# A change to a kernel

A Trainium2 kernel in Tile for eight cores. Each change is traced through the code before it is run; then its result is given, and at the end why.

## The inputs

From the reference program:

~~~python
D_MODEL = 1024
BATCH = 1
SEQ = 512
DEPTH = 1
HEAD_DIM = 64
N_HEADS = D_MODEL // HEAD_DIM
SB_HEADS = N_HEADS // 4
SWA_HEADS = N_HEADS // 2
SWA_KV_HEADS = SWA_HEADS // 4
MOBA_HEADS = N_HEADS - SB_HEADS - SWA_HEADS
SB_W = SB_HEADS * HEAD_DIM
SWA_W = SWA_HEADS * HEAD_DIM
SWA_KV_W = SWA_KV_HEADS * HEAD_DIM
MOBA_W = MOBA_HEADS * HEAD_DIM
MIX_W = SB_W + SWA_W + MOBA_W
IN_W = 3 * SB_W + SWA_W + 2 * SWA_KV_W + 3 * MOBA_W
Q_BLOCK = 128
WINDOW = 128
MOBA_BLOCK = 256
MOBA_TOPK = 3
NUM_BUCKETS = 32
MAX_DISTANCE = 128
BIAS_HEADS = SWA_HEADS + MOBA_HEADS
N_EXPERTS = 32
TOP_K = 4
D_FF = D_MODEL
SWIGLU_LIMIT = 7.0
SWIGLU_ALPHA = 1.702
MOE_BLOCK = 256
EPS = 1e-6
NEG = -1e30
kernel_name = "hymba_style_sb_swa_moba_moe_trunk"
_drawn_inputs = setup_float32
def setup_float32(seed: int = 0) -> dict:
    key = jax.random.key(0)
    ks = jax.random.split(key, 20)
    f32 = jnp.float32
    nrm = lambda k, shape, s: jax.random.normal(k, shape, f32) * s
    return {
        "x": nrm(ks[0], (BATCH, SEQ, D_MODEL), 1.0),
        "c": nrm(ks[1], (BATCH, D_MODEL), 1.0),
        "w_in": nrm(ks[2], (DEPTH, D_MODEL, IN_W), D_MODEL ** -0.5),
        "w_out": nrm(ks[3], (DEPTH, MIX_W, D_MODEL), MIX_W ** -0.5),
        "g_norm_mix": 1.0 + nrm(ks[4], (DEPTH, D_MODEL), 0.1),
        "g_norm_ffn": 1.0 + nrm(ks[5], (DEPTH, D_MODEL), 0.1),
        "g_group": 1.0 + nrm(ks[6], (DEPTH, MIX_W), 0.1),
        "w_mod": nrm(ks[7], (DEPTH, D_MODEL, 6 * D_MODEL), 0.5 * D_MODEL ** -0.5),
        "b_mod": nrm(ks[8], (DEPTH, 6 * D_MODEL), 0.02),
        "swa_sinks": nrm(ks[9], (DEPTH, SWA_HEADS), 1.0),
        "rel_bias": nrm(ks[10], (NUM_BUCKETS, BIAS_HEADS), 0.5),
        "w_router": nrm(ks[11], (DEPTH, D_MODEL, N_EXPERTS), D_MODEL ** -0.5),
        "b_router": nrm(ks[12], (DEPTH, N_EXPERTS), 0.01),
        "w_gate_up": nrm(ks[13], (DEPTH, N_EXPERTS, D_MODEL, 2 * D_FF), D_MODEL ** -0.5),
        "b_gate_up": nrm(ks[14], (DEPTH, N_EXPERTS, 2 * D_FF), 0.02),
        "w_down": nrm(ks[15], (DEPTH, N_EXPERTS, D_FF, D_MODEL), D_FF ** -0.5),
        "b_down": nrm(ks[16], (DEPTH, N_EXPERTS, D_MODEL), 0.02),
        "g_final": 1.0 + nrm(ks[17], (D_MODEL,), 0.1),
    }
def setup_float32(seed=0):
    import zlib
    import numpy as np
    out = dict(_drawn_inputs(seed))
    spreads = {}
    factors = {'swa_sinks': 4.415, 'b_router': 5.638, 'b_gate_up': 8.0, 'b_down': 8.0}
    for name, (base, spread) in spreads.items():
        noise = np.random.default_rng([zlib.crc32(name.encode()), seed]).standard_normal(out[name].shape)
        drawn = base * np.exp(spread * noise) if base else spread * noise
        out[name] = __import__('jax').numpy.asarray(drawn.astype(out[name].dtype))
    for name, factor in factors.items():
        out[name] = (out[name] * factor).astype(out[name].dtype)
    return out
def setup_inputs():
    return {k: jnp.asarray(v).astype(jnp.bfloat16) for k, v in setup_float32(0).items()}
~~~

## The kernel

This version passes the check below. Parts that the changes do not touch are left out, as marked.

~~~python
import math
import ml_dtypes
import numpy as np
import concourse.bass as bass
from concourse import mybir
from concourse.kernels.custom_comms.mesh import (
    tile_mesh_allgather_device,
    tile_mesh_alltoall_device,
)
BF = mybir.dt.bfloat16
F32 = mybir.dt.float32
I32 = mybir.dt.int32
AF = mybir.ActivationFunctionType
ALU = mybir.AluOpType
AX = mybir.AxisListType
C3 = ("core_a", "core_b", "hbm")
GROUPS = [list(range(8))]
NEGV = -1e30
EPS = 1e-6
P = 128
CAP = 96
JCAP = 72
N0 = 11
N1 = 6
def input_shard_spec():
    return {
        "c": (None, C3),
        "w_mod": (None, C3, None),
        "w_out": (None, None, "hbm"),
        "g_norm_ffn": (None, "hbm"),
        "g_final": ("hbm",),
        "swa_sinks": (None, C3),
    }
def _bucket(n):
    n = np.maximum(n, 0)
    nf = np.maximum(n, 1).astype(np.float32)
    large = 16 + (np.log(nf / np.float32(16)) / np.float32(math.log(8.0)) * np.float32(16)).astype(np.int32)
    return np.where(n < 16, n, np.minimum(large, 31))
def _bias_select():
    out = np.zeros((8, 33, 1152), np.float32)
    for pid in range(8):
        h = pid % 2
        for m in range(384):
            d = 255 - m
            if 0 <= d < 128:
                out[pid, _bucket(np.array(d)), m] = 1.0
            else:
                out[pid, 32, m] = NEGV
        for m in range(768):
            d = 510 + h - m
            if d >= 0:
                out[pid, _bucket(np.array(d)), 384 + m] = 1.0
            else:
                out[pid, 32, 384 + m] = NEGV
    return out
def _sb_mask():
    out = np.zeros((8, P, 768), np.float32)
    p = np.arange(P)[:, None]
    for pid in range(8):
        h = pid % 2
        i = np.arange(256)[None, :]
        for kb in range(2):
            out[pid, :, kb * 256:(kb + 1) * 256] = np.where(128 * kb + p < 2 * i + h, 0.0, NEGV)
        i = np.arange(128, 256)[None, :]
        for kb in range(2, 4):
            o = 512 + (kb - 2) * 128
            out[pid, :, o:o + 128] = np.where(128 * kb + p < 2 * i + h, 0.0, NEGV)
    return out
def _consts():
    k = np.arange(P)[:, None]
    m = np.arange(P)[None, :]
    cols = [
        (k == m),
        (k + m == P - 1),
        -(k >= m).astype(np.float32),
        (k < m),
        np.broadcast_to(m, (P, P)),
    ]
    return np.concatenate([np.asarray(c, np.float32) for c in cols], axis=1)
def kernel(tc, ins, outs):
    nc = tc.nc
    out = outs[0]
    bf = ml_dtypes.bfloat16
    pid = nc.partition_id()
    hd = pid // 2
    hh = pid % 2
    par = pid // 4
    csel = nc.inline_tensor(np.stack([np.tile(np.array([1.0 - (r % 2), r % 2, r, 0.0]), (P, 1)) for r in range(8)]).astype(np.float32), name="csel")
    cbias = nc.inline_tensor(_bias_select().astype(bf), name="cbias")
    cmask = nc.inline_tensor(_sb_mask().astype(bf), name="cmask")
    cov = nc.inline_tensor(np.concatenate([np.arange(32)[:, None], np.zeros((32, 2)), np.eye(32), np.tile(CAP + JCAP * np.arange(6), (32, 1)), np.tile(8 * np.arange(4), (32, 1))], 1).astype(np.float32), name="cov")
    cmat = nc.inline_tensor(_consts().astype(bf), name="cmat")
    scr = nc.dram_tensor("bias_scratch", [1, 1152], BF)
    def dep(a, b):
        tc.add_manual_dep(a.ins, b.ins.name, mybir.DependencyInfo(mybir.DependencyClass.Sync, mybir.DependencyReason.DATA), reason="dma throttle")
    def rsq(dst, src):
        nc.gpsimd.tensor_scalar(out=dst, in0=src, scalar1=EPS, scalar2=None, op0=ALU.add)
        nc.gpsimd.tensor_tensor(out=dst, in0=dst, in1=mhalf[:] if len(dst.shape) == 2 else mhalf[:].unsqueeze(2).to_broadcast([P, 4, 2]), op=ALU.pow)
# ... lines 99 to 102 left out
    def wload(dst, src, after=None):
# ... lines 104 to 111 left out
        for _ in range(2):
# ... lines 113 to 119 left out
    with es:
        cst = es.enter_context(tc.sbuf_pool(name="cst", bufs=1))
        w01 = es.enter_context(tc.sbuf_pool(name="w01", bufs=2))
        cm = cst.tile([P, 5 * P], BF, name="cm")
        ident, anti, ntri, stri, iota = [cm[:, i * P:(i + 1) * P] for i in range(5)]
        cones = cst.tile([P, 2 * P + 2], BF, name="cones")
# ... lines 126 to 128 left out
        wz = cst.tile([P, 512], BF, name="wz")
        nc.gpsimd.memset(wz[:], 0.0)
        def warm(dst, n, lhs=None, rhs=None, after=None):
            for _ in range(n):
                w_ = tc.keep_in_program_order(nc.tensor.matmul(dst, lhsT=wz[:, 0:P] if lhs is None else lhs, rhs=wz[:] if rhs is None else rhs, start=True, stop=True))
                if after is not None:
                    dep(w_, after)
                    after = None
        hsel = cst.tile([P, 4], F32, name="hsel")
        x2 = cst.tile([P, 512], F32, name="x2")
        gfin = cst.tile([P, 512], BF, name="gfin")
        modT = cst.tile([P, 48], F32, name="modT")
        rb = cst.tile([P, 32], F32, name="rb")
        bT = cst.tile([P, 96], F32, name="bT")
        covt = cst.tile([32, 45], F32, name="covt")
        u_all = cst.tile([P, 8, 512], BF, name="u_all")
        r_all = cst.tile([P, 8, 34], F32, name="r_all")
        halfm = cst.tile([P, 16], F32, name="halfm")
# ... lines 147 to 149 left out
        def release(n, after=None):
            for _ in range(min(n, len(pend))):
                wload(*pend.pop(0), after)
                after = None
        def load_expert(idx, pool, halves=False, lazy=False):
            put = (lambda d_, s_: pend.append((d_, s_))) if lazy else wload
            sg = ins["w_gate_up"][0, bass.ds(idx, 1)].rearrange("e (k p) f -> p (e k) f", p=P)
            sd = ins["w_down"][0, bass.ds(idx, 1)].rearrange("e (k p) f -> p (e k) f", p=P)
            gu = [[None, None], [None, None]]
            dn = [None, None]
            for hf in range(2):
                for which in range(2):
                    w = pool.tile([P, 8, 512], BF, name=f"gu{hf}{which}")
                    for k in (0, 4):
                        put(w[:, k:k + 4, :], sg[:, k:k + 4, which * 1024 + hf * 512:which * 1024 + hf * 512 + 512])
                    gu[hf][which] = w
            for hf in range(2):
                w = pool.tile([P, 8, 512], BF, name=f"dn{hf}")
                for k in (0, 4):
# ... lines 169 to 172 left out
                    put(w[:, k:k + 4, :], sd[:, k:k + 4, hf * 512:hf * 512 + 512])
                dn[hf] = w
            return gu, dn
        es4 = es.enter_context(contextlib.ExitStack())
        with tc.sbuf_pool(name="att", bufs=1) as at, tc.psum_pool(name="psA", bufs=1) as ps, contextlib.ExitStack() as es3, contextlib.ExitStack() as es2:
            def bank(tag, dt=F32):
                return ps.tile([P, 512 if dt == F32 else 1024], dt, name=tag, bufs={"z": 2, "s": 4, "t": 2}[tag])
            er = es2.enter_context(tc.sbuf_pool(name="early", bufs=1))
            ct = er.tile([P, 1], BF, name="ct")
            nc.sync.dma_start(out=ct[:], in_=ins["c"][0].rearrange("(p o) -> p o", o=1))
            wmod = er.tile([P, 6144], BF, name="wmod")
            nc.sync.dma_start(out=wmod[:, 0:2048], in_=ins["w_mod"][0][:, 0:2048])
            nc.sync.dma_start(out=cm[:, 0:P], in_=cmat[:, 0:P])
            vec = er.tile([60, P], BF, name="vec")
# ... lines 187 to 189 left out
            xt = er.tile([P, 4, 1024], BF, name="xt")
# ... lines 191 to 193 left out
            tcol = at.tile([33, 2], BF, name="tcol")
# ... lines 195 to 197 left out
            cb = er.tile([33, 1152], BF, name="cb")
            nc.sync.dma_start(out=cb[:], in_=cbias[bass.ds(pid, 1)].rearrange("a p t -> (a p) t"))
            win = er.tile([P, 8, 576], BF, name="win")
# ... lines 201 to 205 left out
            cact = at.tile([P, 1], BF, name="cact")
            nc.scalar.activation(cact[:], ct[:], AF.Silu)
            tc.keep_in_program_order(nc.scalar.preload_act_table_set("natural_log_exp_and_others"))
            vecT = at.tile([P, 60], F32, name="vecT")
            bmodT = vecT[:, 0:48]
            def mod_mine(c0, c1, tag, keep=False):
                n = c1 - c0
                pm = bank("t")
                for j in range(n):
                    m_ = nc.tensor.matmul(pm[:, j:j + 1], lhsT=wmod[:, (c0 + j) * P:(c0 + j + 1) * P], rhs=cact[:], start=True, stop=True)
                    if keep and j == 0:
                        tc.keep_in_program_order(m_)
                mine = at.tile([P, n], F32, name=f"mine{tag}")
                cp = nc.vector.tensor_copy(mine[:], pm[:, 0:n])
                allm = at.tile([P, 8, n], F32, name=f"allm{tag}")
                tile_mesh_allgather_device(tc, allm[:], mine[:], "R p f -> S p R f", replica_groups=GROUPS)
                return cp, allm
            _, alla = mod_mine(0, 16, "a")
# ... lines 224 to 229 left out
            A1 = at.tile([P, 8], F32, name="A1")
            a1i = nc.vector.scalar_tensor_tensor(out=A1[:], in0=modT[:, 8:16], scalar=1.0, in1=vecT[:, 48:56], op0=ALU.add, op1=ALU.mult)
            ssq = at.tile([P, 4], F32, name="ssq")
            xn = xt
            junk = er.tile([P, 1024], BF, name="junk")
            junk2 = er.tile([P, 1024], BF, name="junk2")
            rstd = at.tile([P, 4], F32, name="rstd")
            epsb = cst.tile([P, 1], F32, name="epsb")
            nc.vector.memset(epsb[:], EPS)
            mhalf = cst.tile([P, 4], F32, name="mhalf")
            nc.vector.memset(mhalf[:], -0.5)
            hT = er.tile([P, 8, 512], BF, name="hT")
# ... lines 242 to 262 left out
            vrow = er.tile([1, 1152], BF, name="vrow")
# ... lines 264 to 267 left out
            ggrow = er.tile([16, 64], BF, name="ggrow")
# ... lines 269 to 271 left out
            nmsb = at.tile([P, 768], BF, name="nmsb")
            nc.sync.dma_start(out=nmsb[:], in_=cmask[bass.ds(pid, 1)].rearrange("a p t -> (a p) t"))
            sinkc = at.tile([P, 1], BF, name="sinkc")
            nc.sync.dma_start(out=sinkc[:], in_=ins["swa_sinks"][0:1, 0:1].to_broadcast([P, 1]))
            tc.keep_in_program_order(nc.sync.dma_start(out=scr[:, :], in_=vrow[:]))
            bsw = at.tile([P, 256], BF, name="bsw")
            bmb = at.tile([P, 768], BF, name="bmb")
            scf = scr[:, :]
            def hankel(off, step, n):
                return bass.AP(tensor=scf.tensor, offset=off, ap=[[step, P], [1, n]])
            wo = at.tile([P, 8, 512], BF, name="wo")
# ... lines 283 to 286 left out
            xres = at.tile([P, 512], BF, name="xres")
            small.append((xres[:], ins["x"][0].rearrange("(t p) d -> t p d", p=P)[bass.ds(hd, 1), :, bass.ds(hh * 512, 512)].rearrange("a p d -> (a p) d")))
            wr = at.tile([P, 8, 32], BF, name="wr")
            small.append((wr[:], ins["w_router"][0].rearrange("(k p) e -> p k e", p=P)))
            wrh = at.tile([P, 4, 32], BF, name="wrh")
            small.append((wrh[:], ins["w_router"][0].rearrange("(a k p) e -> a p k e", p=P, k=4)[bass.ds(hh, 1)].rearrange("a p k e -> (a p) k e")))
            brb = at.tile([P, 32], BF, name="brb")
            small.append((brb[:], ins["b_router"][0:1, :].to_broadcast([P, 32])))
            small.append((gfin[:], ins["g_final"][:].unsqueeze(0).to_broadcast([P, 512])))
            bgu = at.tile([96, P], BF, name="bgu")
# ... lines 297 to 310 left out
            recv = at.tile([P, 8, P], BF, name="recv")
            qs = at.tile([P, 256], BF, name="qs")
            kk = at.tile([P, 512], BF, name="kk")
            qw = at.tile([64, 512], BF, name="qw")
            kw = at.tile([64, 512], BF, name="kw")
            v = at.tile([P, 4, 192], BF, name="v")
            def projT(c0, rhs, n):
                pp = bank("s")
                for o in range(0, n, 256):
                    for k in range(8):
                        nc.tensor.matmul(pp[:, o:o + 256], lhsT=win[:, k, c0:c0 + P], rhs=rhs(k, o), start=k == 0, stop=k == 7)
                return pp
# ... lines 323 to 330 left out
            sinkc32 = at.tile([P, 1], F32, name="sinkc32")
# ... lines 332 to 335 left out
            half = at.tile([P, 32], F32, name="half")
            nc.gpsimd.tensor_scalar(out=half[:], in0=modT[:, 16:48], scalar1=hsel[:, 0:1], scalar2=None, op0=ALU.mult)
            half2 = at.tile([P, 32], F32, name="half2")
            nc.gpsimd.tensor_scalar(out=half2[:], in0=modT[:, 16:48], scalar1=hsel[:, 1:2], scalar2=None, op0=ALU.mult)
            hv, hv2 = [a[:].rearrange("p (q h k) -> p q h k", h=2, k=4) for a in (half, half2)]
            nc.gpsimd.tensor_tensor(out=halfm[:].rearrange("p (q k) -> p q k", k=4), in0=hv[:, :, 0], in1=hv2[:, :, 1], op=ALU.add)
            A2h = at.tile([P, 4], F32, name="A2h")
# ... lines 343 to 345 left out
            for n_, col in enumerate((gt1h, A2h[:])):
                dg = at.tile([P, 4, P], BF, name=f"dg{n_}")
# ... lines 348 to 350 left out
            shb = at.tile([P, 8], BF, name="shb")
# ... lines 352 to 362 left out
            ggT = at.tile([P, 8], F32, name="ggT")
# ... lines 364 to 385 left out
            es2.close()
            w2 = es4.enter_context(tc.sbuf_pool(name="w2", bufs=1, side="right", reuse_waits="tile"))
            lt = es3.enter_context(tc.sbuf_pool(name="late", bufs=1))
            ea = lt.tile([P, 768], F32, name="ea")
            sp = lt.tile([P, 768], BF, name="sp")
            nmx = lt.tile([P, 8], F32, name="nmx")
            mx = lt.tile([P, 4], F32, name="mx")
            sm = lt.tile([P, 8], F32, name="sm")
            es_ = lt.tile([P, 4], F32, name="es_")
# ... lines 395 to 398 left out
            pm = lt.tile([P, 768], BF, name="pm")
# ... lines 400 to 409 left out
            pw = lt.tile([P, 4, 256], BF, name="pw")
# ... lines 411 to 425 left out
            aT = lt.tile([P, 768], BF, name="aT")
            nc.scalar.activation(aT[:, 0:512], za[:, :], AF.Exp)
            nc.scalar.activation(aT[:, 512:768], zb[:, 0:256], AF.Exp)
            gt1b = lt.tile([P, 512], BF, name="gt1b")
            A2b = lt.tile([P, 512], F32, name="A2b")
# ... lines 431 to 439 left out
            pmT = lt.tile([P, 6, P], BF, name="pmT")
# ... lines 441 to 444 left out
            pwT = lt.tile([P, 8, P], BF, name="pwT")
# ... lines 446 to 450 left out
            src = lt.tile([P, 8, P], BF, name="src")
            srcv = src[:].rearrange("p (t d) f -> p d t f", d=2)
            def to_src(dst, s):
                nc.vector.tensor_copy(dst[:, 0], s)
                nc.vector.tensor_copy(dst[:, 1], dst[:, 0])
# ... lines 456 to 476 left out
            rrow = lt.tile([1, 64], BF, name="rrow")
# ... lines 478 to 491 left out
            for j in range(4):
                wg_ = nc.vector.tensor_tensor(out=wo[:, 2 * j:2 * j + 2, :], in0=wo[:, 2 * j:2 * j + 2, :], in1=gt1b[:].unsqueeze(1).to_broadcast([P, 2, 512]), op=ALU.mult)
                dep(wg_, src_i)
            release(N1, src_i)
            tile_mesh_alltoall_device(tc, recv[:], src[:], replica_groups=GROUPS)
            sq = lt.tile([P, 4, 256], BF, name="pw")[:].rearrange("p a b -> p (a b)").rearrange("p (a b) -> p a b", b=P)
            mg = lt.tile([P, 8, P], BF, name="pwT")
# ... lines 499 to 504 left out
            def lhs(a, g, j):
                return a[64:128, j, :] if g == 2 else a[0:64, 4 * g + j, :]
# ... lines 507 to 513 left out
            rs = lt.tile([P, 4], F32, name="rs")
# ... lines 515 to 525 left out
            pay = lt.tile([P, 512], BF, name="pay")
            payf = lt.tile([P, 34], F32, name="payf")
            uT = lt.tile([P, 768], BF, name="sp")
            ujunk = lt.tile([P, 768], BF, name="aT")
            nc.vector.tensor_tensor(out=pay[:, 0:512], in0=x2[:], in1=A2b[:], op=ALU.mult)
            tile_mesh_allgather_device(tc, u_all[:], pay[:], "R p f -> S p R f", replica_groups=GROUPS, stream="half0")
            nc.scalar.activation(ujunk[:, 0:512], x2[:], AF.Square, accum_out=payf[:, 32:33])
            nc.vector.memset(payf[:, 33:34], 0.0)
# ... lines 534 to 540 left out
            pay_i = nc.vector.tensor_copy(payf[:, 0:32], pl[:, 0:32])
            tile_mesh_allgather_device(tc, r_all[:], payf[:], "R p f -> S p R f", replica_groups=GROUPS, stream="half1")
            gate = lt.tile([P, 1], F32, name="gate")
            gate_i = tc.keep_in_program_order(nc.gpsimd.memset(gate[:], 0.0))
            release(24, gate_i)
        moe = es.enter_context(tc.sbuf_pool(name="moe", bufs=1, reuse_waits="tile"))
        psm = es.enter_context(tc.psum_pool(name="psM", bufs=2))
        wt[2] = load_expert(pid * 4 + 2, w2)
        wt[3] = load_expert(pid * 4 + 3, w01)
        ufv = r_all[:].rearrange("p (t d) f -> p t d f", d=2)
        tiny = lambda n, name, dt=F32: moe.tile([P] + list(n), dt, name=name)
# ... lines 552 to 556 left out
        L = tiny([4, 32], "L")
        nc.vector.tensor_tensor(out=L[:], in0=lg[:, :, 0:32], in1=rst2[:].unsqueeze(2).to_broadcast([P, 4, 32]), op=ALU.mult)
        nc.vector.tensor_tensor(out=L[:], in0=L[:], in1=rb[:].unsqueeze(1).to_broadcast([P, 4, 32]), op=ALU.add)
        m8 = tiny([4, 8], "m8")
        for t in range(4):
            nc.vector.max(out=m8[:, t, :], in_=L[:, t, :])
        mk = tiny([1, 4, 32], "mk", BF)
        nc.vector.tensor_tensor(out=mk[:, 0], in0=L[:], in1=m8[:, :, 3:4].to_broadcast([P, 4, 32]), op=ALU.is_ge)
        warm(psm.tile([P, 512], F32, name="gu", bufs=4)[:, :], 9, rhs=u_all[:, 7, :])
        pp = psm.tile([P, 512], F32, name="g")
        nc.tensor.matmul(pp[:, 0:128], lhsT=stri, rhs=mk[:, 0].rearrange("p a b -> p (a b)"), start=True, stop=False, skip_group_check=True)
        for t in range(3):
            nc.tensor.matmul(pp[:, (t + 1) * 32:128], lhsT=ones, rhs=mk[:, 0, t:t + 1, :].to_broadcast([P, 3 - t, 32]), start=False, stop=t == 2, skip_group_check=True)
        posp = tiny([4, 32], "posp")
        nc.vector.scalar_tensor_tensor(out=posp[:], in0=pp[:, 0:128].rearrange("p (a b) -> p a b", a=4), scalar=1.0, in1=mk[:, 0], op0=ALU.add, op1=ALU.mult)
        poso = tiny([4, 4], "poso")
        nc.vector.tensor_scalar(out=poso[:], in0=posp[:, :, bass.ds(pid * 4, 4)], scalar1=-1.0, scalar2=None, op0=ALU.add)
        ex = tiny([4, 40], "ex")
        nc.vector.tensor_tensor(out=ex[:, :, 0:32], in0=L[:], in1=m8[:, :, 0:1].to_broadcast([P, 4, 32]), op=ALU.subtract)
        nc.vector.tensor_tensor(out=ex[:, :, 32:40], in0=m8[:], in1=m8[:, :, 0:1].to_broadcast([P, 4, 8]), op=ALU.subtract)
        nc.scalar.activation(ex[:], ex[:], AF.Exp)
        tc.keep_in_program_order(nc.scalar.preload_act_table_set("sigmoid_and_others"))
        wsum = tiny([4], "wsum")
        nc.vector.tensor_reduce(out=wsum[:], in_=ex[:, :, 32:36], axis=AX.X, op=ALU.add)
        nc.vector.reciprocal(wsum[:], wsum[:])
        wts = tiny([4, 32], "wts")
        nc.vector.tensor_tensor(out=wts[:], in0=ex[:, :, 0:32], in1=wsum[:].unsqueeze(2).to_broadcast([P, 4, 32]), op=ALU.mult)
        wtso = tiny([4, 4], "wtso")
        nc.vector.tensor_copy(wtso[:], wts[:, :, bass.ds(pid * 4, 4)])
        ow4 = tiny([4, 4 * CAP], "ow4", BF)
        yT4 = tiny([8, 4 * CAP], "yT4", BF)
        def mm4(pairs, rhs, cap, n, loop):
            if loop:
                with tc.For_i(0, 4) as i4:
                    for pg, wf in pairs:
                        for k in range(n):
                            nc.tensor.matmul(pg[:, bass.ds(i4 * cap, cap)], lhsT=wf(k, bass.ds(i4 * P, P)), rhs=rhs(k), start=k == 0, stop=k == n - 1, skip_group_check=True)
                return
            for pg, wf in pairs:
                for i4 in range(4):
                    for k in range(n):
                        nc.tensor.matmul(pg[:, i4 * cap:(i4 + 1) * cap], lhsT=wf(k, slice(i4 * P, (i4 + 1) * P)), rhs=rhs(k), start=k == 0, stop=k == n - 1, skip_group_check=True)
        def v4(pg, cap):
            return pg[:, 0:4 * cap].rearrange("p (a b) -> p a b", a=4)
        def stage_a(pos, w, sfx="", pool=moe, cap=CAP, ow=None):
            oh = pool.tile([P, 4, cap], BF, name="oh" + sfx, bufs=2 if not sfx else 1)
            if ow is None:
                ow = pool.tile([P, 4, cap], BF, name="ow" + sfx, bufs=1)
            for t in range(4):
                nc.vector.tensor_scalar(out=oh[:, t, :], in0=iota[:, 0:cap], scalar1=pos[t], scalar2=rst2[:, t:t + 1], op0=ALU.is_equal, op1=ALU.mult)
            for t in range(4):
                nc.vector.tensor_scalar(out=ow[:, t, :], in0=iota[:, 0:cap], scalar1=pos[t], scalar2=w[t], op0=ALU.is_equal, op1=ALU.mult)
            xT = pool.tile([P, 8, cap], BF, name="xT" + sfx, bufs=2 if not sfx else 1)
            for hf in range(2):
                pgt = psm.tile([P, 512], F32, name="g")
                mm4([(pgt, lambda t, sl, hf=hf: u_all[:, 2 * t + hf, sl])], lambda t: oh[:, t, :], cap, 4, sfx == "x")
                pg = v4(pgt, cap)
                if hf == 0:
                    for d4 in range(4):
                        nc.scalar.activation(xT[:, d4, :], pg[:, d4, :], AF.Identity, bias=modT[:, 24 + d4:25 + d4])
                else:
                    nc.vector.tensor_tensor(out=xT[:, 4:8, :], in0=pg, in1=modT[:, 28:32].unsqueeze(2).to_broadcast([P, 4, cap]), op=ALU.add)
            return xT, ow
        def stage_b(xT, groups, sfx="", pool=moe, cap=CAP):
            g = pool.tile([P, 8, cap], BF, name="gt" + sfx, bufs=2 if not sfx else 1)
            u = pool.tile([P, 8, cap], BF, name="ut" + sfx, bufs=1)
            sg = pool.tile([P, 8, cap], BF, name="sg" + sfx, bufs=1)
            for hf, (wg, wu, b1, b2) in enumerate(groups):
                hs = slice(hf * 4, hf * 4 + 4)
                pgs = {}
                if sfx == "x":
                    pgs = [psm.tile([P, 512], F32, name="gu", bufs=4) for _ in range(2)]
                    mm4([(p_, lambda k, sl, w=w: w[:, k, sl]) for p_, w in zip(pgs, (wg, wu))], lambda k: xT[:, k, :], cap, 8, True)
                for n_, (dst, w, b) in enumerate(((g, wg, b1), (u, wu, b2))):
                    if sfx == "x":
                        pg = pgs[n_]
                    else:
                        pg = psm.tile([P, 512], F32, name="gu", bufs=4)
                        mm4([(pg, lambda k, sl, w=w: w[:, k, sl])], lambda k: xT[:, k, :], cap, 8, False)
                    nc.vector.tensor_tensor(out=dst[:, hs], in0=v4(pg, cap), in1=b.unsqueeze(2).to_broadcast([P, 4, cap]), op=ALU.add)
                    if dst is g:
                        nc.vector.tensor_scalar(out=g[:, hs], in0=g[:, hs], scalar1=7.0, scalar2=None, op0=ALU.min)
                        nc.scalar.activation(sg[:, hs], g[:, hs], AF.Sigmoid, scale=1.702)
                        nc.vector.tensor_tensor(out=g[:, hs], in0=g[:, hs], in1=sg[:, hs], op=ALU.mult)
                nc.vector.tensor_scalar(out=u[:, hs], in0=u[:, hs], scalar1=8.0, scalar2=-6.0, op0=ALU.min, op1=ALU.max)
                nc.vector.tensor_tensor(out=g[:, hs], in0=u[:, hs], in1=g[:, hs], op=ALU.mult)
            return g
        def stage_c(g, dn, b2, yT):
            for hf in range(2):
                py = psm.tile([P, 4, CAP], F32, name="gu", bufs=4)
                for d4 in range(4):
                    for f in range(8):
                        nc.tensor.matmul(py[:, d4, :], lhsT=dn[hf][:, f, d4 * P:(d4 + 1) * P], rhs=g[:, f, :], start=f == 0, stop=f == 7, skip_group_check=True)
                for d4 in range(4):
                    d = hf * 4 + d4
                    if hf == 0:
                        nc.scalar.activation(yT[:, d, :], py[:, d4, :], AF.Identity, bias=b2[:, d:d + 1], scale=modT[:, 40 + d:41 + d])
                    else:
                        nc.vector.tensor_scalar(out=yT[:, d, :], in0=py[:, d4, :], scalar1=modT[:, 40 + d:41 + d], scalar2=b2[:, d:d + 1], op0=ALU.mult, op1=ALU.add)
        def stage_d(s):
            cs = slice(s * P, (s + 1) * P)
            owT = moe.tile([P, 512], BF, name=f"owT{s}")
            y = moe.tile([P, 1024], BF, name=f"y{s}")
            pt = psm.tile([P, 1024], BF, name="g")
            for t in range(4):
                nc.tensor.transpose(pt[:, t * P:(t + 1) * P], ow4[:, t, cs], ident)
            nc.vector.tensor_copy(owT[:], pt[:, 0:512])
            pt = psm.tile([P, 1024], BF, name="y")
            for d in range(8):
                nc.tensor.transpose(pt[:, d * P:(d + 1) * P], yT4[:, d, cs], ident)
            nc.scalar.copy(y[:], pt[:, :])
            return owT, y
        def part(ow_y, d8):
            return ow_y[0][:, (d8 // 2) * P:(d8 // 2 + 1) * P], ow_y[1][:, (d8 % 2) * 512:(d8 % 2) * 512 + 512]
        col = lambda ap, e: [ap[:, t, e:e + 1] for t in range(4)]
        bg = lambda e: bT[:, e * 16:(e + 1) * 16]
        bg2 = tiny([4, 8], "bg2")
        nc.gpsimd.tensor_tensor(out=bg2[:], in0=bT[:, 64:96].rearrange("p (e d) -> p e d", d=8), in1=modT[:, 40:48].unsqueeze(1).to_broadcast([P, 4, 8]), op=ALU.mult)
        bdn = lambda e: bg2[:, e]
        tiles = {}
        sl4 = lambda i: slice(i * CAP, (i + 1) * CAP)
        tiles[0] = stage_a(col(poso, 0), col(wtso, 0), ow=ow4[:, :, sl4(0)])
        po = psm.tile([P, 512], F32, name="y")
        for t in range(4):
            nc.tensor.matmul(po[0:32, 0:1], lhsT=mk[:, 0, t, :], rhs=ones[:, 0:1], start=t == 0, stop=t == 3)
        over = moe.tile([32, 6], F32, name="over")
        nc.vector.tensor_tensor(out=over[:], in0=covt[:, 35:41], in1=po[0:32, 0:1].to_broadcast([32, 6]), op=ALU.is_lt)
        nov = moe.tile([32, 1], F32, name="nov")
        nc.vector.tensor_reduce(out=nov[:], in_=over[:], axis=AX.X, op=ALU.add)
        novb = moe.tile([32, 1], BF, name="novb")
        nc.vector.tensor_copy(novb[:], nov[:])
        po = psm.tile([P, 512], F32, name="y")
        nc.tensor.matmul(po[0:32, 0:1], lhsT=stri[0:32, 0:32], rhs=novb[:], start=True, stop=True)
        nc.tensor.matmul(po[:, 1:2], lhsT=ones[0:32, :], rhs=novb[:], start=True, stop=True)
        jstart = moe.tile([32, 1], F32, name="jstart")
        nc.vector.tensor_copy(jstart[:], po[0:32, 0:1])
        rnd = moe.tile([1, 6], F32, name="rnd")
        nc.vector.tensor_tensor(out=rnd[:, 0:4], in0=covt[0:1, 41:45], in1=po[0:1, 1:2].to_broadcast([1, 4]), op=ALU.is_lt)
        nc.vector.tensor_reduce(out=rnd[:, 5:6], in_=rnd[:, 0:4], axis=AX.X, op=ALU.add)
        nrnd = moe.tile([1, 1], I32, name="nrnd")
        nc.vector.tensor_copy(nrnd[:], rnd[:, 5:6])
        jcur = moe.tile([32, 1], F32, name="jcur")
        nc.vector.tensor_copy(jcur[:], hsel[0:32, 2:3])
        def groups(gu, b):
            return [(gu[hf][0], gu[hf][1], b[:, hf * 4:hf * 4 + 4], b[:, 8 + hf * 4:12 + hf * 4]) for hf in range(2)]
        def job(pool, sfx):
            t32 = lambda n, name, dt=F32: pool.tile([32, n], dt, name=name + sfx)
            pt_ = lambda n, name, dt=F32: pool.tile([P] + list(n), dt, name=name + sfx)
            d = t32(1, "jd")
            nc.vector.tensor_tensor(out=d[:], in0=jcur[:], in1=jstart[:], op=ALU.subtract)
            s1 = t32(1, "js")
            nc.vector.tensor_tensor(out=s1[:], in0=d[:], in1=nov[:], op=ALU.is_lt)
            sel = t32(1, "jsel")
            nc.vector.scalar_tensor_tensor(out=sel[:], in0=d[:], scalar=0.0, in1=s1[:], op0=ALU.is_ge, op1=ALU.mult)
            selb = t32(P, "jselb", BF)
            nc.vector.tensor_copy(selb[:], sel[:].to_broadcast([32, P]))
            rhs = t32(35, "jrhs", BF)
            nc.vector.tensor_copy(rhs[:], covt[:, 0:35])
            nc.vector.tensor_copy(rhs[:, 1:2], d[:])
            pj = psm.tile([P, 512], F32, name="y")
            nc.tensor.matmul(pj[:, 0:35], lhsT=selb[:], rhs=rhs[:], start=True, stop=True)
            jv = pt_([35], "jv")
            nc.vector.tensor_copy(jv[:], pj[:, 0:35])
            je = pool.tile([1, 1], I32, name="je" + sfx)
            nc.vector.tensor_copy(je[:], jv[0:1, 0:1])
            ereg = nc.values_load(je[0:1, 0:1], engines=[mybir.EngineType.SP, mybir.EngineType.Pool], min_val=0, max_val=31, skip_runtime_bounds_check_because="the index of one of 32 experts")
            bj = pool.tile([24, P], BF, name="bj" + sfx)
            nc.gpsimd.dma_start(out=bj[0:16, :], in_=ins["b_gate_up"][0, bass.ds(ereg, 1)].rearrange("e (a b) -> (e a) b", b=P))
            nc.gpsimd.dma_start(out=bj[16:24, :], in_=ins["b_down"][0, bass.ds(ereg, 1)].rearrange("e (a b) -> (e a) b", b=P))
            gu, dn = load_expert(ereg, w01, halves=True)
            sl = jv[:, 3:35].unsqueeze(1).to_broadcast([P, 4, 32])
            tmp = pt_([4, 32], "jtmp")
            jp = pt_([4], "jp")
            jw = pt_([4], "jw")
            off = pt_([1], "joff")
            nc.vector.tensor_scalar(out=off[:], in0=jv[:, 1:2], scalar1=-float(JCAP), scalar2=-float(CAP) - 1.0, op0=ALU.mult, op1=ALU.add)
            nc.vector.tensor_tensor(out=tmp[:], in0=posp[:], in1=sl, op=ALU.mult)
            nc.vector.tensor_reduce(out=jp[:], in_=tmp[:], axis=AX.X, op=ALU.add)
            nc.vector.tensor_scalar(out=jp[:], in0=jp[:], scalar1=off[:], scalar2=None, op0=ALU.add)
            nc.vector.tensor_tensor(out=tmp[:], in0=wts[:], in1=sl, op=ALU.mult)
            nc.vector.tensor_reduce(out=jw[:], in_=tmp[:], axis=AX.X, op=ALU.add)
            pb = psm.tile([P, 1024], BF, name="y")
            nc.tensor.transpose(pb[:, 0:24], bj[:], ident[0:24, 0:24])
            bjT = pt_([24], "bjT")
            nc.vector.tensor_copy(bjT[:, 0:8], pb[:, 0:8])
            nc.vector.tensor_scalar(out=bjT[:, 8:16], in0=pb[:, 8:16], scalar1=1.0, scalar2=None, op0=ALU.add)
            nc.vector.tensor_tensor(out=bjT[:, 16:24], in0=pb[:, 16:24], in1=modT[:, 40:48], op=ALU.mult)
            c1 = lambda ap: [ap[:, t:t + 1] for t in range(4)]
            return c1(jp), c1(jw), groups(gu, bjT[:, 0:16]), dn, bjT
        def job_down(g, ow, dn, bjT, sfx, pool):
            owT = pool.tile([JCAP, 512], BF, name="owTj" + sfx)
            pt = psm.tile([P, 1024], BF, name="g")
            for t in range(4):
                nc.tensor.transpose(pt[0:JCAP, t * P:(t + 1) * P], ow[:, t, :], ident)
            nc.vector.tensor_copy(owT[:], pt[0:JCAP, 0:512])
            ys = []
            for c in range(2):
                yT = pool.tile([P, 4, JCAP], BF, name=f"yTj{c}" + sfx)
                y = pool.tile([JCAP, 512], BF, name=f"yj{c}" + sfx)
                py = psm.tile([P, 512], F32, name="gu", bufs=4)[:, 0:4 * JCAP].rearrange("p (a b) -> p a b", a=4)
                ds_ = [hf * 4 + c * 2 + i for hf in range(2) for i in range(2)]
                for n_, d in enumerate(ds_):
                    for f in range(8):
                        nc.tensor.matmul(py[:, n_, 0:JCAP], lhsT=dn[c][:, f, n_ * P:(n_ + 1) * P], rhs=g[:, f, :], start=f == 0, stop=f == 7, skip_group_check=True)
                for n_, d in enumerate(ds_):
                    if n_ % 2 == 0:
                        nc.scalar.activation(yT[:, n_, :], py[:, n_, 0:JCAP], AF.Identity, bias=bjT[:, 16 + d:17 + d], scale=modT[:, 40 + d:41 + d])
                    else:
                        nc.vector.tensor_scalar(out=yT[:, n_, :], in0=py[:, n_, 0:JCAP], scalar1=modT[:, 40 + d:41 + d], scalar2=bjT[:, 16 + d:17 + d], op0=ALU.mult, op1=ALU.add)
                ys.append((yT, y))
            for c in range(2):
                yT, y = ys[c]
                pt = psm.tile([P, 1024], BF, name="y")
                for n_ in range(4):
                    nc.tensor.transpose(pt[0:JCAP, n_ * P:(n_ + 1) * P], yT[:, n_, :], ident)
                if c == 0:
                    nc.vector.tensor_copy(y[:], pt[0:JCAP, 0:512])
                else:
                    nc.scalar.copy(y[:], pt[0:JCAP, 0:512])
            return owT, ys[0][1], ys[1][1]
        def round_down(g, ow, dn, bjT, pool):
            owT = pool.tile([JCAP, 512], BF, name="owTjx")
            y = pool.tile([JCAP, 1024], BF, name="yjx")
            yT = pool.tile([P, 8, JCAP], BF, name="yTjx")
            pt = psm.tile([P, 1024], BF, name="g")
            for t in range(4):
                nc.tensor.transpose(pt[0:JCAP, t * P:(t + 1) * P], ow[:, t, :], ident)
            nc.vector.tensor_copy(owT[:], pt[0:JCAP, 0:512])
            pys = [psm.tile([P, 512], F32, name="gu", bufs=4) for _ in range(2)]
            mm4([(p_, lambda f, sl, w=w: w[:, f, sl]) for p_, w in zip(pys, dn)], lambda f: g[:, f, :], JCAP, 8, True)
            for d in range(8):
                nc.vector.tensor_scalar(out=yT[:, d, :], in0=v4(pys[d // 2 % 2], JCAP)[:, d // 4 * 2 + d % 2, :], scalar1=modT[:, 40 + d:41 + d], scalar2=bjT[:, 16 + d:17 + d], op0=ALU.mult, op1=ALU.add)
            pt = psm.tile([P, 1024], BF, name="y")
            for d in range(8):
                nc.tensor.transpose(pt[0:JCAP, d * P:(d + 1) * P], yT[:, d, :], ident)
            nc.vector.tensor_copy(y[:], pt[0:JCAP, :])
            return owT, y
        def job_part(o, c, d8):
            return o[0][:, (d8 // 2) * P:(d8 // 2 + 1) * P], o[1 + c][:, (d8 % 2) * 256:(d8 % 2) * 256 + 256]
        act, oy = {}, {}
        for i in range(4):
            gu, dn = wt[i]
            act[i] = stage_b(tiles[i][0], groups(gu, bg(i)))
            if i == 0:
                jobp = job(moe, "")
            if i < 3:
                tiles[i + 1] = stage_a(col(poso, i + 1), col(wtso, i + 1), ow=ow4[:, :, sl4(i + 1)])
            else:
                tiles[4] = stage_a(jobp[0], jobp[1], "j", moe, JCAP)
            if i > 1:
                oy[i - 2] = stage_d(i - 2)
            stage_c(act[i], dn, bdn(i), yT4[:, :, sl4(i)])
            if i == 2:
                es4.close()
                fp = es.enter_context(tc.sbuf_pool(name="fin", bufs=1, side="right", reuse_waits="tile"))
                tiny = lambda n, name, dt=F32: fp.tile([P] + list(n), dt, name=name)
                acc = tiny([8, 512], "acc", BF)
        oy[2] = stage_d(2)
        for d8 in range(8):
            pc = psm.tile([P, 512], F32, name="g" if d8 % 2 else "y")
            for e in range(3):
                l, r_ = part(oy[e], d8)
                nc.tensor.matmul(pc[:, :], lhsT=l, rhs=r_, start=e == 0, stop=e == 2)
            if d8 % 2:
                nc.scalar.copy(acc[:, d8, :], pc[:, :])
            else:
                nc.vector.tensor_copy(acc[:, d8, :], pc[:, :])
        gj = stage_b(tiles[4][0], jobp[2], "j", moe, JCAP)
        nr = nc.values_load(nrnd[0:1, 0:1], min_val=0, max_val=4, skip_runtime_bounds_check_because="2048 assignments fill at most 21 jobs, eight a round")
        with tc.If(nr > 1):
            with tc.For_i(1, nr):
                nc.vector.tensor_scalar(out=jcur[:], in0=jcur[:], scalar1=8.0, scalar2=None, op0=ALU.add)
                jp, jw, grp, dn, bj_ = job(fp, "x")
                xT, ow = stage_a(jp, jw, "x", fp, JCAP)
                o = round_down(stage_b(xT, grp, "x", fp, JCAP), ow, dn, bj_, fp)
                for d8 in range(8):
                    pc = psm.tile([P, 512], F32, name="g")
                    l, r_ = part(o, d8)
                    nc.tensor.matmul(pc[:, :], lhsT=l, rhs=r_, start=True, stop=True)
                    nc.vector.tensor_tensor(out=acc[:, d8, :], in0=acc[:, d8, :], in1=pc[:, :], op=ALU.add)
        rcv = tiny([8, 512], "rcv", BF)
        tile_mesh_alltoall_device(tc, rcv[:], acc[:], replica_groups=GROUPS)
        oj = job_down(gj, tiles[4][1], jobp[3], jobp[4], "", moe)
        accj = [tiny([8, 256], f"accj{c}", BF) for c in range(2)]
        rcvj = [tiny([8, 256], f"rcvj{c}", BF) for c in range(2)]
        for c in range(2):
            for d4 in range(4):
                pc = psm.tile([P, 512], F32, name="g" if d4 % 2 else "y")
                for h in range(2):
                    l, r_ = job_part(oj, c, 2 * d4 + h)
                    nc.tensor.matmul(pc[:, h * 256:(h + 1) * 256], lhsT=l, rhs=r_, start=True, stop=True)
                dst = accj[c][:, 2 * d4:2 * d4 + 2, :].rearrange("p a b -> p (a b)")
                if d4 % 2:
                    nc.scalar.copy(dst, pc[:, :])
                else:
                    nc.vector.tensor_copy(dst, pc[:, :])
        for c in range(2):
            tile_mesh_alltoall_device(tc, rcvj[c][:], accj[c][:], replica_groups=GROUPS, stream=f"half{c}")
        pf = [psm.tile([P, 512], F32, name="gu", bufs=4) for _ in range(2)]
        for c in range(2):
            for r in range(8):
                nc.tensor.matmul(pf[c][:, 0:256], lhsT=ident, rhs=rcv[:, r, c * 256:(c + 1) * 256], start=r == 0, stop=False)
        x3 = [tiny([256], f"x3{c}") for c in range(2)]
        fin = [tiny([256], f"fin{c}", BF) for c in range(2)]
        fall = [tiny([8, 512], "acc", BF)[:].rearrange("p a b -> p (a b)")[:, 0:2048].rearrange("p (a b) -> p a b", b=256), tiny([8, 256], "fall1", BF)[:]]
        ss = tiny([4], "ss")
        sall = tiny([8, 4], "sall")
        nc.vector.memset(ss[:], 0.0)
        for c in range(2):
            cs = slice(c * 256, c * 256 + 256)
            for r in range(8):
                nc.tensor.matmul(pf[c][:, 0:256], lhsT=ident, rhs=rcvj[c][:, r, :], start=False, stop=r == 7)
            nc.vector.tensor_tensor(out=x3[c][:], in0=pf[c][:, 0:256], in1=x2[:, cs], op=ALU.add)
            sq_i = nc.scalar.activation(pf[c][:, 256:512], x3[c][:], AF.Square, accum_out=ss[:, c:c + 1])
            fin_i = nc.vector.tensor_tensor(out=fin[c][:], in0=x3[c][:], in1=gfin[:, cs], op=ALU.mult)
            if c == 1:
                dep(fin_i, sq_i)
            if c == 1:
                tc.keep_in_program_order(nc.scalar.preload_act_table_set("natural_log_exp_and_others"))
                tile_mesh_allgather_device(tc, sall[:], ss[:], "R p f -> S p R f", replica_groups=GROUPS)
            tile_mesh_allgather_device(tc, fall[c], fin[c][:], "R p f -> S p R f", replica_groups=GROUPS, stream=f"half{c}")
        fs = tiny([4], "fs")
        nc.vector.tensor_reduce(out=fs[:], in_=sall[:].rearrange("p (t d) f -> p t (d f)", d=2), axis=AX.X, op=ALU.add)
        nc.scalar.activation(fs[:], fs[:], AF.Ln, bias=epsb[:], scale=1.0 / 1024)
        nc.scalar.activation(fs[:], fs[:], AF.Exp, scale=-0.5)
        ov = out[0].rearrange("(t p) (h c f) -> c p t h f", p=P, h=2, c=2)
        for c in range(2):
            ob = tiny([8, 256], f"accj{c}", BF)
            for t in range(4):
                sl = slice(2 * t, 2 * t + 2)
                nc.vector.tensor_scalar(out=ob[:, sl, :], in0=fall[c][:, sl, :], scalar1=fs[:, t:t + 1], scalar2=None, op0=ALU.mult)
                (nc.sync if t % 2 else nc.scalar).dma_start(out=ov[c][:, t], in_=ob[:, sl, :])
~~~

## The check

Each version is built for the chip and then run in the instruction-level simulator with its race detector on. The run must end, and the outputs must be finite and agree with the reference within bounds. A version can fail by a data race, a semaphore race, a deadlock, NaN or inf, wrong values, a read of memory that it has not written, or a refusal by the build. The simulator fills memory that was never written with NaN and refuses most reads of bytes that still belong to an earlier tile. Tile gives a tile its slot at its first write; tiles of one tag take their slots in the order in which the code first writes them, while other ready work may be reordered; a deadlock over slots is found when the kernel is built.

## Change 1, to the kernel above

~~~diff
--- before.py
+++ after.py
@@ -21,7 +21,7 @@
 CAP = 96
 JCAP = 72
 N0 = 11
-N1 = 6
+N1 = 5
 def input_shard_spec():
     return {
         "c": (None, C3),
@@ -821,21 +821,9 @@
                 nc.scalar.copy(acc[:, d8, :], pc[:, :])
             else:
                 nc.vector.tensor_copy(acc[:, d8, :], pc[:, :])
-        gj = stage_b(tiles[4][0], jobp[2], "j", moe, JCAP)
-        nr = nc.values_load(nrnd[0:1, 0:1], min_val=0, max_val=4, skip_runtime_bounds_check_because="2048 assignments fill at most 21 jobs, eight a round")
-        with tc.If(nr > 1):
-            with tc.For_i(1, nr):
-                nc.vector.tensor_scalar(out=jcur[:], in0=jcur[:], scalar1=8.0, scalar2=None, op0=ALU.add)
-                jp, jw, grp, dn, bj_ = job(fp, "x")
-                xT, ow = stage_a(jp, jw, "x", fp, JCAP)
-                o = round_down(stage_b(xT, grp, "x", fp, JCAP), ow, dn, bj_, fp)
-                for d8 in range(8):
-                    pc = psm.tile([P, 512], F32, name="g")
-                    l, r_ = part(o, d8)
-                    nc.tensor.matmul(pc[:, :], lhsT=l, rhs=r_, start=True, stop=True)
-                    nc.vector.tensor_tensor(out=acc[:, d8, :], in0=acc[:, d8, :], in1=pc[:, :], op=ALU.add)
         rcv = tiny([8, 512], "rcv", BF)
         tile_mesh_alltoall_device(tc, rcv[:], acc[:], replica_groups=GROUPS)
+        gj = stage_b(tiles[4][0], jobp[2], "j", moe, JCAP)
         oj = job_down(gj, tiles[4][1], jobp[3], jobp[4], "", moe)
         accj = [tiny([8, 256], f"accj{c}", BF) for c in range(2)]
         rcvj = [tiny([8, 256], f"rcvj{c}", BF) for c in range(2)]
@@ -850,12 +838,25 @@
                     nc.scalar.copy(dst, pc[:, :])
                 else:
                     nc.vector.tensor_copy(dst, pc[:, :])
-        for c in range(2):
-            tile_mesh_alltoall_device(tc, rcvj[c][:], accj[c][:], replica_groups=GROUPS, stream=f"half{c}")
         pf = [psm.tile([P, 512], F32, name="gu", bufs=4) for _ in range(2)]
         for c in range(2):
             for r in range(8):
                 nc.tensor.matmul(pf[c][:, 0:256], lhsT=ident, rhs=rcv[:, r, c * 256:(c + 1) * 256], start=r == 0, stop=False)
+        nr = nc.values_load(nrnd[0:1, 0:1], min_val=0, max_val=4, skip_runtime_bounds_check_because="2048 assignments fill at most 21 jobs, eight a round")
+        with tc.If(nr > 1):
+            with tc.For_i(1, nr):
+                nc.vector.tensor_scalar(out=jcur[:], in0=jcur[:], scalar1=8.0, scalar2=None, op0=ALU.add)
+                jp, jw, grp, dn, bj_ = job(fp, "x")
+                xT, ow = stage_a(jp, jw, "x", fp, JCAP)
+                o = round_down(stage_b(xT, grp, "x", fp, JCAP), ow, dn, bj_, fp)
+                for d8 in range(8):
+                    pc = psm.tile([P, 512], F32, name="g")
+                    l, r_ = part(o, d8)
+                    nc.tensor.matmul(pc[:, :], lhsT=l, rhs=r_, start=True, stop=True)
+                    for c in range(2):
+                        nc.vector.tensor_tensor(out=accj[c][:, d8, :], in0=accj[c][:, d8, :], in1=pc[:, c * 256:(c + 1) * 256], op=ALU.add)
+        for c in range(2):
+            tile_mesh_alltoall_device(tc, rcvj[c][:], accj[c][:], replica_groups=GROUPS, stream=f"half{c}")
         x3 = [tiny([256], f"x3{c}") for c in range(2)]
         fin = [tiny([256], f"fin{c}", BF) for c in range(2)]
         fall = [tiny([8, 512], "acc", BF)[:].rearrange("p a b -> p (a b)")[:, 0:2048].rearrange("p (a b) -> p a b", b=256), tiny([8, 256], "fall1", BF)[:]]
~~~

### Trace

1. The diff, in order.
   - `N1` goes from 6 to 5: one fewer weight load in `release(N1, src_i)`.
   - The `gj` stage, `nr` and the `tc.If` / `tc.For_i` block leave their place before `rcv`.
   - `gj = stage_b(...)` returns after the alltoall of `acc` (tags "gu", "gtj", "utj", "sgj").
   - The alltoalls of `accj` leave their place before `pf`.
   - After the `pf` matmuls on `rcv` come `nr`, the If, the loop, and then the `accj` alltoalls. The loop adds `pc` into `accj[c][:, d8, :]` instead of `acc[:, d8, :]`.

2. `N1`: could a load be lost? `load_expert` puts 4×2 gate/up and 2×2 down pieces, 12 by the printed loops. `release` pops `min(n, len(pend))`, and `release(24, gate_i)` pops the rest. Two lazy experts give 24 pieces; after 11 and 5, 8 remain, below 24. `wload`, part of `load_expert` and the lazy calls are left out. On the printed counts nothing stays pending.

3. Does `acc` leave too early? Its first contents come from the `for e in range(3)` block, which writes all eight `d8` slices. No line writes `acc` later, since the loop's adds now go to `accj`. The send is complete in content, and the overflow rounds must reach the sum through `accj`.

4. Are the `accj` indices right? For c=0, `ds_` is [0,1,4,5]; `job_part` takes columns `(d8%2)*256`, so slice d8 holds token block d8//2, half d8%2, and that half's first 256 features. For c=1 it is [2,3,6,7], the second 256. In the loop, `round_down` transposes yT d=0..7 into y in feature order, and `part` takes `(d8%2)*512`. Thus `pc[:, c*256:(c+1)*256]` is that half's c-th 256.
   - d8=0: c=0 gets features 0..255, c=1 gets 256..511.
   - d8=3: block 1, half 1; c=0 gets 512..767, c=1 gets 768..1023.
   - d8=7: block 3, half 1, likewise.
   Operands are [P,256] each, with one PSUM input, which VectorE may read. The layouts agree, and each round is added once.

5. Who writes `accj` before the loop reads it? The d4 loop writes slices 2*d4 and 2*d4+1 for d4=0..3, all eight, in both tiles. Those copies precede the loop, and the sends follow it. With the If skipped the sends carry the same bytes. Closed.

6. Can "gu" run out? The tag has 4 slots, and `pf` holds two from its first matmul until its last accesses, after the loop. Same-tag first writes keep code order, so `pf` comes before the loop tiles. In a trip, `stage_b` hf=0 takes two, both written by one `mm4`; the two additions into g and u read them and free them. hf=1 takes the freed two, and `round_down` takes two after hf=1's additions. The yT tensor_scalars free those. At most 2+2=4 are live. None of these reads depends on `pf` finishing, and slots come from a free pool, not by fixed rotation. A second trip starts with the same two free. Before the loop, the `py` tiles end with their eight evacuations. No cycle.

7. Is an open accumulation in `pf` damaged? `start=r == 0` on columns 0:256 sets the bits; the `rcvj` matmuls use `start=False` after the loop. The Trainium skill's PSUM page says a first matmul clears bits only in its own bank and written quadrants. Loop tiles sit in other banks: "g" 2, "gu" 4, "y" 2, eight in all. The partial sum survives.

8. Could the moved If meet a collective badly? `rcv` is consumed by `pf` matmuls earlier in code than the If, and `acc` was sent before that, needing nothing from the loop. Each core can therefore supply its peers before entering the loop. `nr` comes from `mk` over all gathered tokens, the same count on every core. No printed line makes one core's `acc` send wait on another core's loop. The internals of the mesh helper are not printed; tracked tile accesses order its use.

9. Do weights or `gj` operands change owner? `w01` has two slots per tag: wt[3] and the job's expert precede the loop. wt[3] ends at `stage_c` i=3; the job's at `job_down`, now before the loop. Slots are freer than before. `gj` reads `tiles[4]` and `jobp`, written earlier; the names of the tiles that the loop takes from `fp` carry "x". No new tag appears, so space does not grow. `jcur` is read by the first `job` before the loop increments it.

10. `fall[0]` reuses tag "acc" after `rcv`'s alltoall, as an ordered tile reuse; the loop no longer touches `acc`. `pc` in "g" is read by two VectorE adds before reuse.

11. Weighing: the riskiest access is the loop's "gu" use while `pf` holds two banks; step 6 closes it with two banks sufficing per `mm4`. The residual risk is the loop lying between the collectives. The forecast is a pass.

Verdict before the run: it passes the check (chance of passing: 75 in 100).

### Result

The version deadlocked.

~~~text
concourse.bass_interp.DeadlockException: Deadlock detected!
Tile gu_2664 (needed by I-2535, BassTileConditionalBlock from kernel.py::846) is waiting for a slot of tag 'gu' (without tag= or offset=, a tile's tag is its name) of pool 'psM' (bufs=4); only 2 of that tag's slots are held (by gu_2510, gu_2511), but this control-flow block can't start until as many are free as its body uses.
If the tiles on a line above must be live at the same time, raise bufs= for their tag or give some of them another tag.
Core 0, ins I-2831, InstRemoteDMABroadcastHostgenTriggerAnt from custom_comms/mesh.py::144 deadlocked waiting for instruction I-2809, InstTensorTensor from kernel.py::857 to complete in instruction I-2831
Core 0, ins I-2831, InstRemoteDMABroadcastHostgenTriggerAnt from custom_comms/mesh.py::144 deadlocked waiting for instruction I-2813, InstTensorTensor from kernel.py::857 to complete in instruction I-2831
Core 0, ins I-2832, InstRemoteWaitInc from custom_comms/mesh.py::156 deadlocked waiting for instruction I-2831, InstRemoteDMABroadcastHostgenTrig
~~~

## Trying a fix

The message says that block I-2535, the `tc.If` at line 846, cannot start until its body's "gu" slots are free; gu_2510 and gu_2511 hold two. Those are the two `pf` tiles, the only "gu" tiles kept past that point. Eleven lines on, 857 is the loop's add into `accj`; sends I-2831 and wait I-2832 (line cut) follow it. The ring is: `pf` waits for `rcvj`, `rcvj` for the `accj` sends, the sends for the block, the block for `pf`'s slots. The body writes six "gu" tiles, two per `mm4`, over four slots. Step 6 counted two live at a time, but the block reserves its need on entry. Moving the If below `pf` set this off. All eight PSUM banks are taken, so `pf` must start after the block; the early `acc` send can stay.

~~~diff
--- before.py
+++ after.py
@@ -839,8 +839,4 @@
                 else:
                     nc.vector.tensor_copy(dst, pc[:, :])
-        pf = [psm.tile([P, 512], F32, name="gu", bufs=4) for _ in range(2)]
-        for c in range(2):
-            for r in range(8):
-                nc.tensor.matmul(pf[c][:, 0:256], lhsT=ident, rhs=rcv[:, r, c * 256:(c + 1) * 256], start=r == 0, stop=False)
         nr = nc.values_load(nrnd[0:1, 0:1], min_val=0, max_val=4, skip_runtime_bounds_check_because="2048 assignments fill at most 21 jobs, eight a round")
         with tc.If(nr > 1):
@@ -858,4 +854,8 @@
         for c in range(2):
             tile_mesh_alltoall_device(tc, rcvj[c][:], accj[c][:], replica_groups=GROUPS, stream=f"half{c}")
+        pf = [psm.tile([P, 512], F32, name="gu", bufs=4) for _ in range(2)]
+        for c in range(2):
+            for r in range(8):
+                nc.tensor.matmul(pf[c][:, 0:256], lhsT=ident, rhs=rcv[:, r, c * 256:(c + 1) * 256], start=r == 0, stop=False)
         x3 = [tiny([256], f"x3{c}") for c in range(2)]
         fin = [tiny([256], f"fin{c}", BF) for c in range(2)]
~~~

Every "gu" tile written before the If now ends in an access that needs nothing from the block, so all four slots come free. Code order makes `pf` take its two slots afterwards. The sums, tags and space stay the same. The new risk is that `rcv` has its first reader after the block, so its arrival is pending across the If; each core's `acc` send still precedes its own If, so no ring over cores is visible. Chance of passing: 85 in 100.

The patched version passed the check.

The pass bears out that the two `pf` tiles held slots that the block needed; it does not show whether one "gu" tile could have stayed open across the block, nor whether the loop ran, and the patched version was not run on a chip. The patch cures the fault and keeps the early `acc` send. It gives up summing `rcv` before the block. "so `pf` must start after the block" is too strong: both "g" slots come free before the block, so by the printed counts the body's "gu" tiles could have moved there.

## Why change 1 failed

The rule that decides the case is the message's own: a conditional block cannot start until as many slots of a tag are free as its body uses. The block is scheduled as one unit, so its need is met before its first instruction, not at each tile's first write. No figure for the need is printed, but with two of four slots free it must be more than two.

Before the change, `pf` was created after the block and after the `accj` sends. No tile that waited for the block held a "gu" slot when it started, and the patched version has that order again.

On a chip. The build stops while the instructions are being ordered, so no program exists and nothing reaches a chip.

The trace in hindsight. Step 6 is the wrong one: "At most 2+2=4 are live" and "No cycle." It counted slots trip by trip, as each tile in the body claims its slot at its own first write, and did not check that a conditional block can start only when as many are free as its body uses.

Its remark that none of the loop's reads depends on `pf` finishing looked in one direction. What mattered was the reverse: `pf`, opened with `stop=False` before the block, is finished by `rhs=rcvj[c][:, r, :]`, which depends on the block's writes to `accj`.

Step 11 repeated the closure, "two banks sufficing per `mm4`", and placed the remaining risk in the loop lying between the collectives. In the patched version the loop still lies there, and it passed. Steps 3 to 5, on the contents of `acc` and `accj`, hold.

To carry over. When a change moves a `tc.If` or loop block past the first write of a long-lived tile, compare the slots its body uses per tag with those free at its start, and ask whether the holder can finish only after the block.
